# A change to a kernel

A Trainium2 kernel in Tile. Each change is traced through the code before it is run; then its result is given, and at the end why.

## The inputs

From the reference program:

~~~python
D_MODEL = 1024
BATCH = 1
SEQ = 1024
DEPTH = 1
GRID_W = 64
ATT_HEADS = 8
ATT_KV_HEADS = 2
ATT_HEAD_DIM = 64
ATT_WIDTH = ATT_HEADS * ATT_HEAD_DIM
ATT_KV_WIDTH = ATT_KV_HEADS * ATT_HEAD_DIM
ROPE_AXIS_DIM = ATT_HEAD_DIM // 2
ROPE_THETA = 10000.0
Q_BLOCK = 128
HG_HEADS = 4
HG_F_DIM = 128
HG_I_DIM = 128
HG_F_WIDTH = HG_HEADS * HG_F_DIM
HG_WIDTH = HG_HEADS * HG_I_DIM
HG_CHUNK = 64
MIN_FORGET = 1e-6
N_BRANCHES = 2
N_EXPERTS = 16
EC_CAPACITY_FACTOR = 2
EXPERT_FF = 2048
NORM_EPS = 1e-6
IN_SPLITS = (ATT_WIDTH, ATT_KV_WIDTH, ATT_KV_WIDTH,
             HG_F_WIDTH, HG_F_WIDTH, HG_F_WIDTH,
             HG_WIDTH, HG_WIDTH,
             N_BRANCHES * D_MODEL)
IN_WIDTH = sum(IN_SPLITS)
kernel_name = "hybrid_gqa_hgrn2_ecmoe_encoder"
_drawn_inputs = setup_inputs
def setup_inputs(seed: int = 0) -> dict:
    key = jax.random.key(seed)
    ks = jax.random.split(key, 20)
    L, D = DEPTH, D_MODEL
    f32 = jnp.float32
    def nrm(k, shape, fan_in, scale=1.0):
        return jax.random.normal(k, shape, f32) * (scale * fan_in ** -0.5)
    def gain(k, shape):
        return 1.0 + 0.02 * jax.random.normal(k, shape, f32)
    return {
        "x": jax.random.normal(ks[0], (BATCH, SEQ, D), f32),
        "c": jax.random.normal(ks[1], (BATCH, D), f32),
        "ada_w": nrm(ks[2], (L, D, 6 * D), D, 0.5),
        "ada_b": 0.02 * jax.random.normal(ks[3], (L, 6 * D), f32),
        "norm_mix_w": gain(ks[4], (L, D)),
        "norm_ffn_w": gain(ks[5], (L, D)),
        "w_in": nrm(ks[6], (L, D, IN_WIDTH), D),
        "q_norm_w": gain(ks[7], (L, ATT_HEAD_DIM)),
        "k_norm_w": gain(ks[8], (L, ATT_HEAD_DIM)),
        "hg_lower_bounds": jax.random.normal(ks[9], (L, 2, HG_F_WIDTH), f32),
        "hg_norm_w": gain(ks[10], (L, HG_I_DIM)),
        "w_branch_att": nrm(ks[11], (L, ATT_WIDTH, D), ATT_WIDTH),
        "w_branch_hg": nrm(ks[12], (L, HG_WIDTH, D), HG_WIDTH),
        "w_out": nrm(ks[13], (L, D, D), D),
        "w_router": nrm(ks[14], (L, D, N_EXPERTS), D),
        "w_exp_gate": nrm(ks[15], (L, N_EXPERTS, D, EXPERT_FF), D),
        "w_exp_up": nrm(ks[16], (L, N_EXPERTS, D, EXPERT_FF), D),
        "w_exp_down": nrm(ks[17], (L, N_EXPERTS, EXPERT_FF, D), EXPERT_FF),
    }
def setup_inputs(seed=0):
    import zlib
    import numpy as np
    out = dict(_drawn_inputs(seed))
    spreads = {}
    factors = {'ada_b': 4.483,
     'norm_mix_w': 8.0,
     'norm_ffn_w': 8.0,
     'q_norm_w': 8.0,
     'k_norm_w': 8.0,
     'hg_norm_w': 8.0}
    for name, (base, spread) in spreads.items():
        noise = np.random.default_rng([zlib.crc32(name.encode()), seed]).standard_normal(out[name].shape)
        drawn = base * np.exp(spread * noise) if base else spread * noise
        out[name] = __import__('jax').numpy.asarray(drawn.astype(out[name].dtype))
    for name, factor in factors.items():
        out[name] = (out[name] * factor).astype(out[name].dtype)
    return out
~~~

## The kernel

This version passes the check below. Parts that the changes do not touch are left out, as marked.

~~~python
from contextlib import ExitStack, contextmanager
import numpy as np
import concourse.bass as bass
import concourse.tile as tile
from concourse import mybir
from concourse._compat import with_exitstack
F32 = mybir.dt.float32
F32R = mybir.dt.float32r
BF16 = mybir.dt.bfloat16
I32 = mybir.dt.int32
U32 = mybir.dt.uint32
U8 = mybir.dt.uint8
AF = mybir.ActivationFunctionType
ALU = mybir.AluOpType
AX = mybir.AxisListType
PSUM = bass.MemoryType.PSUM
DRAM = bass.MemoryType.DRAM
P = 128
D = 1024
S = 1024
KT = D // P
NT = S // P
HD = 64
FF = 2048
NE = 16
CAP = 128
EPS = 1e-6
# ... lines 28 to 31 left out
def trunk(ctx, tc, t, out, dbg=None):
# ... lines 33 to 45 left out
    def load(dst, src):
        return nc.sync.dma_start(dst, src)
    def store(dst, src):
        return nc.gpsimd.dma_start(dst, src)
    const = ctx.enter_context(tc.tile_pool(name="const", bufs=1))
    dram = ctx.enter_context(tc.tile_pool(name="dram", bufs=1, space=DRAM))
    hpool = ctx.enter_context(tc.tile_pool(name="hpool", bufs=1))
    mix = ctx.enter_context(ExitStack())
    wst = mix.enter_context(tc.tile_pool(name="wst", bufs=1))
# ... lines 55 to 59 left out
    def in_order(*engines):
# ... lines 61 to 64 left out
        prev = {}
        for i in traced[start:]:
            if i.engine in engines:
                if i.engine in prev:
                    tc.add_manual_dep(i, prev[i.engine].name,
                                      mybir.DependencyInfo(mybir.DependencyClass.NoSync, mybir.DependencyReason.DATA))
                prev[i.engine] = i
    def split(src, hi, lo, eng=None):
        first = nc.scalar.copy(hi, src)
        (eng or nc.vector).tensor_tensor(lo, src, hi.bitcast(F32), ALU.subtract)
        return first
    WB = dict(wr=3, wh=4, wl=4)
    def wraw(srcs, kk):
        n = 1024 // kk
        raw = wst.tile([P, kk, n], F32, name="wr", bufs=WB["wr"])
# ... lines 80 to 86 left out
    def wunit(srcs, kk, gain=None):
        return wparts(wraw(srcs, kk), kk, gain)
    def wparts(raw, kk, gain=None):
# ... lines 90 to 92 left out
        hi = wst.tile([P, kk, n], F32R, name="wh", bufs=WB["wh"])
        lo = wst.tile([P, kk, n], F32R, name="wl", bufs=WB["wl"])
        split(raw, hi, lo)
        return hi, lo
    def wcols(w, c0, n, k0=0, kk=KT):
        return w[k0 * P:(k0 + kk) * P, c0:c0 + n].rearrange("(k p) n -> p k n", p=P)
    ident = const.tile([P, P], F32, name="ident")
# ... lines 100 to 102 left out
    mhalf = const.tile([P, 8], F32, name="mhalf")
    nc.gpsimd.memset(mhalf, -0.5)
    def rsqrt(dst, ss, n, scale):
        nc.gpsimd.tensor_scalar(dst, ss, scale, EPS, op0=ALU.mult, op1=ALU.add)
        return nc.gpsimd.tensor_tensor(dst, dst, mhalf[:, :n], ALU.pow)
# ... lines 108 to 116 left out
    def h4(name, shape, dt=F32R):
        return hpool.tile(shape, dt, name=name, tag="H", bufs=16)
    ahead = [h4("ahead", [P, 2, 512], F32) for _ in range(KT)]
    hTh = [[h4("hTh", [P, 2, 512]) for _ in range(4)]]
    hTl = [[h4("hTl", [P, 2, 512]) for _ in range(4)]]
    def xT(parts, n, k):
        return parts[n][k // 2][:, k % 2]
    psA_cm = tc.tile_pool(name="psA", bufs=1, space=PSUM)
    psA = psA_cm.__enter__()
    def ps_g():
        return psA.tile([P, 512], F32, name="g", bufs=2)
    def ps_s():
        return psA.tile([P, 512], F32, name="s", bufs=3)
    def ps_t():
        return psA.tile([P, 512], F32, name="t", bufs=2)
    def ps_o():
        return psA.tile([P, 512], F32, name="o", bufs=1)
    att1_cm = tc.tile_pool(name="att1", bufs=1)
# ... lines 135 to 141 stand in the diff
    def gemm_tok(cb, us, part=range(NT // 2)):
        for i2 in part:
            p = ps_g()
            for r in range(2):
                i = 2 * i2 + r
                n, q = divmod(i, 4)
                for k in range(KT):
                    wh, wl = us[k // 4]
                    xh = xT(hTh, n, k)[:, q * P:(q + 1) * P]
                    xl = xT(hTl, n, k)[:, q * P:(q + 1) * P]
                    o = p[:, r * 256:(r + 1) * 256]
                    nc.tensor.matmul(o, xh, wh[:, k % 4], start=k == 0, stop=False)
                    nc.tensor.matmul(o, xh, wl[:, k % 4], start=False, stop=False)
                    nc.tensor.matmul(o, xl, wh[:, k % 4], start=False, stop=k == KT - 1)
            cb(i2, p.rearrange("p (r n) -> p r n", r=2))
    def gemm_feat(c0, cb):
        wh, wl = wunit([wcols(w_in, c0, P)], KT)
        for n in range(2):
            p = ps_g()
            for k in range(KT):
                nc.tensor.matmul(p, wh[:, k], xT(hTh, n, k), start=k == 0, stop=False)
                nc.tensor.matmul(p, wh[:, k], xT(hTl, n, k), start=False, stop=False)
# ... lines 164 to 169 stand in the diff
    d_sg = dram.tile([2 * D, S], F32, name="d_sg")
    d_oa = dram.tile([512, S], F32, name="d_oa")
    d_oh = dram.tile([512, S], F32, name="d_oh")
    d_mod = dram.tile([6, D], F32, name="d_mod")
    def stage(eng, p, dst, func=AF.Copy):
        s = stg.tile(list(p.shape), F32, name="stg", tag="stg", bufs=2)
        if eng is nc.scalar:
            nc.scalar.activation(s, p, func)
        else:
            nc.vector.tensor_copy(s, p)
        store(dst, s)
    def pair(dst, i2):
        return dst[i2 * 256:(i2 + 1) * 256].rearrange("(r p) n -> p r n", p=P)
    def rope(src, i, nh, j):
        st = att1.tile([P, 2, nh], F32, name="rst", bufs=2)
        sq = att1.tile([P, nh, HD], F32, name="rsq", tag="ra", bufs=2)
        sv = src.rearrange("p (h d) -> p h d", h=nh)
        nc.scalar.activation(sq, sv, AF.Square)
        nc.vector.tensor_reduce(st[:, 0], sq, AX.X, ALU.add)
        rsqrt(st[:, 1], st[:, 0], nh, 1.0 / HD)
        a = att1.tile([P, nh, HD], F32, name="ra", tag="ra", bufs=2)
        b = att1.tile([P, nh, HD], F32, name="rb", bufs=2)
        nc.vector.tensor_tensor(a, sv, rt[:, j, 0, i:i + 1].to_broadcast([P, nh, HD]), ALU.mult)
        s5 = src.rearrange("p (h a e d) -> p h a e d", h=nh, a=2, e=2)
        b5 = b.rearrange("p h (a e d) -> p h a e d", a=2, e=2)
        t5 = rt[:, j, 1, i:i + 1].rearrange("p o (a e d) -> p o a e d", a=2, e=2)
        for e in range(2):
            nc.vector.tensor_tensor(b5[:, :, :, e], s5[:, :, :, 1 - e],
                                    t5[:, :, :, e].to_broadcast([P, nh, 2, 16]), ALU.mult)
        nc.vector.tensor_tensor(a, a, b, ALU.add)
        nc.vector.tensor_tensor(b, a, st[:, 1].to_broadcast([P, nh, HD]) if False else
                                st[:, 1].unsqueeze(2).to_broadcast([P, nh, HD]), ALU.mult)
        return b
    def on_q1(i, p):
        stage(nc.scalar, p, d_q1[i * P:(i + 1) * P])
    def on_kv(i, p):
        b = rope(p[:, 0:P], i, 2, 1)
        kk = att1.tile([P, 2, 2, HD], F32R, name="kk", tag="qs", bufs=2)
        ll = att1.tile([P, 2, HD], F32R, name="ll", bufs=2)
        for e in range(2):
            nc.scalar.copy(kk[:, :, e], b)
        nc.vector.tensor_tensor(ll, b, kk[:, :, 0].bitcast(F32), ALU.subtract)
        q = ps_t()
        for g in range(2):
# ... lines 214 to 220 stand in the diff
    with tc.tile_pool(name="start", bufs=1) as sp:
        rows = sp.tile([P, P], F32, name="rows")
        nc.vector.memset(rows, 0.0)
        for o, n, src in ((nb + 16, 8, t["c"].rearrange("l (r p) -> (l r) p", p=P)),
                          (0, nb, t["ada_b"].rearrange("l (r p) -> (l r) p", p=P)),
                          (nb, 8, t["norm_mix_w"].rearrange("l (r p) -> (l r) p", p=P)),
                          (nb + 8, 8, t["norm_ffn_w"].rearrange("l (r p) -> (l r) p", p=P)),
                          (nb + 24, 8, t["hg_lower_bounds"].rearrange("l b (r p) -> (l b r) p", p=P))):
            nc.scalar.dma_start(rows[o:o + n], src)
        cs = sp.tile([P, 3, NT + 1, 16], F32, name="cs")
        nc.scalar.dma_start(cs, t["rope"])
        qw = sp.tile([P, 2, HD], F32, name="qw")
        nc.scalar.dma_start(qw[:, 0], t["q_norm_w"].to_broadcast([P, HD]))
        nc.scalar.dma_start(qw[:, 1], t["k_norm_w"].to_broadcast([P, HD]))
        p = ps_t()
        nc.tensor.transpose(p[:, :P], rows, ident)
        nc.vector.tensor_copy(cols, p[:, :P])
        xs = {}
        def x_load(i):
            xt = sp.tile([P, D], F32, name="xt", bufs=4)
            load(xt, x[i * P:(i + 1) * P])
# ... lines 242 to 248 stand in the diff
            nc.vector.tensor_scalar(xt, xt, st[:, 1:2], None, op0=ALU.mult)
        def x_turn(i, half):
            xt = xs[i]
            p = ps_s()
            for j in range(4):
                k = half * 4 + j
                nc.tensor.transpose(p[:, j * P:(j + 1) * P], xt[:, k * P:(k + 1) * P], ident)
# ... lines 256 to 259 left out
        park = [att1.tile([P, 2, 512], F32, name="park", tag="qT", bufs=4) for _ in range(2)]
        def x_park(i, p):
            for g in range(2):
                nc.scalar.copy(park[g][:, :, i * P:(i + 1) * P], p[:, 2 * g:2 * g + 2])
        def x_mod(i, half, p=None, eng=None):
            hf = sp.tile([P, 4, P], F32, name="hf", bufs=4)
            for j in range(4):
                k = half * 4 + j
                src = park[j // 2][:, j % 2, i * P:(i + 1) * P] if p is None else p[:, j]
# ... lines 269 to 275 left out
        accs = [sp.tile([P, 2, 512], F32, name="acc", bufs=2) for _ in range(2)]
# ... lines 277 to 281 left out
        def ada_acc(half, k):
            acc, a = accs[half], ada[half, k]
# ... lines 284 to 304 left out
        def first(i, p, ks):
            n, q = divmod(i, 4)
            for k in ks:
                wh, wl = fw[k // 2]
                xh = xT(hTh, n, k)[:, q * P:(q + 1) * P]
                xl = xT(hTl, n, k)[:, q * P:(q + 1) * P]
# ... lines 311 to 329 left out
        with in_order(*ORD):
# ... lines 331 to 389 left out
            for j in range(2):
                for a in range(2):
                    for e in range(2):
# ... lines 393 to 399 left out
                        nc.gpsimd.tensor_tensor(rt[:, j, 0, :, o:o + 16], tab(0), wgt(e), ALU.mult)
                        nc.gpsimd.tensor_tensor(rt[:, j, 1, :, o:o + 16], tab(1 + e), wgt(1 - e), ALU.mult)
            lraw = cols[:, nb + 24:nb + 32]
            sm = sp.tile([P, 3, 8], F32, name="sm")
            nc.vector.tensor_tensor(sm[:, 0], lraw, lraw, ALU.subtract)
            nc.scalar.activation(sm[:, 0], sm[:, 0], AF.Exp)
            nc.vector.reciprocal(sm[:, 1], sm[:, 0])
            nc.vector.tensor_tensor(sm[:, 2], sm[:, 0], sm[:, 1], ALU.mult)
            nc.vector.tensor_tensor(lb, sm[:, 2], sm[:, 2], ALU.subtract)
            nc.vector.tensor_scalar(omlb, lb, -1.0, 1.0, op0=ALU.mult, op1=ALU.add)
        for i in range(4):
            first_out(i, fp[i])
        for i in range(4, NT):
            with tc.issue_after(xm[XM[i - 4]].ins):
                x_norm(i)
            for half in range(2):
                x_mod(i, half, x_turn(i, half))
        for i in range(4, NT):
# ... lines 418 to 507 stand in the diff
    def gemm_z(h):
        for j in range(3):
            r0 = (3 * h + j) * P
            gemm_feat(zcols[j] + h * P,
                      lambda n, p, r0=r0: stage(nc.scalar, p, d_zq[r0:r0 + P, n * 512:(n + 1) * 512]))
    def gemm_hi(o):
        gemm_tok(lambda i2, p: stage(nc.scalar, p, pair(d_hi[:, o:o + 256], i2)), wtok(C_HI + o))
    def gemm_hg(o):
        gemm_tok(lambda i2, p: stage(nc.scalar, p, pair(d_hg[:, o:o + 256], i2)), wtok(C_HG + o))
    with tc.tile_pool(name="hg", bufs=1) as hp:
        masks = hp.tile([P, 6, 4, P], U8, name="masks")
        m32 = hp.tile([P, 6, P], I32, name="m32", tag="tmp", bufs=1)
        load(m32, t["masks"])
        for c in range(4):
            nc.vector.tensor_copy(masks[:, :, c], m32)
        hgw = hp.tile([P, P], F32, name="hgw")
        load(hgw, t["hg_norm_w"].to_broadcast([P, P]))
        def tl(name, shape=None, bufs=1):
            return hp.tile(shape or [P, S], F32, name=name, bufs=bufs)
# ... lines 527 to 530 left out
        def scores(q, f, k, A):
# ... lines 532 to 534 left out
            for li, L in enumerate(LEVELS):
                km = tl("km", bufs=2)
                nc.scalar.copy(km.rearrange("p (b h l) -> p b h l", h=2, l=L), diag(k, L))
                for g in range(2):
                    s = ps_s()
                    for c in range(4):
                        sl = slice((g * 4 + c) * P, (g * 4 + c + 1) * P)
# ... lines 542 to 545 left out
                    else:
                        for b in range(P // L):
                            j0, i0 = b * L, (b ^ 1) * L
# ... lines 549 to 560 left out
        def states(h, d, k, T, v):
            St = tl(f"S{d}", [P, NT, P])
            order = list(range(NT)) if d == 0 else list(range(NT - 1, -1, -1))
            prev = None
            for g in (range(2) if d == 0 else (1, 0)):
# ... lines 566 to 572 left out
                for c in (range(4) if d == 0 else range(3, -1, -1)):
# ... lines 574 to 583 left out
                    prev = nx
            return St
        def head1(h):
# ... lines 587 to 609 left out
            for g in range(2):
                sl = slice(g * 512, (g + 1) * 512)
# ... lines 612 to 621 left out
            for g in range(2):
                po = ps_o()
                for c in range(4):
                    cc = 4 * g + c
                    w = po[:, c * P:(c + 1) * P]
                    sl = slice(cc * P, (cc + 1) * P)
# ... lines 628 to 634 left out
        def head2(h, o):
# ... lines 636 to 642 left out
            st = tl("st", [P, 2, NT], 2)
# ... lines 644 to 676 left out
    with tc.tile_pool(name="mg", bufs=1) as mp:
        def mod_row(j, fin):
            acc = mp.tile([P, D], F32, name="acc")
            for k in range(KT):
                a = wst.tile([P, D], F32, name="wr", bufs=WB["wr"])
# ... lines 682 to 691 left out
            for n in range(2):
                sl = slice(n * 512, (n + 1) * 512)
# ... lines 694 to 703 left out
        def part(j):
            b, k = divmod(j, 4)
            r = wst.tile([P, S], F32, name="wr", bufs=WB["wr"])
            load(r, (d_oa, d_oh)[b][k * P:(k + 1) * P])
            for z, n in zip(parts[b], ("och", "ocl")):
                z.append(mp.tile([P, S], F32R, name=n, bufs=8))
# ... lines 710 to 713 left out
        for d in range(KT):
            for b in range(2):
                r0 = b * D + d * P
# ... lines 717 to 725 left out
        for dp in range(4):
            wa = wunit([wcols(w_att, dp * 256, 256, 0, 4)], 4)
            wb = wunit([wcols(w_hg, dp * 256, 256, 0, 4)], 4)
            for dd in range(2):
                d = 2 * dp + dd
                for n in range(2):
                    sl = slice(n * 512, (n + 1) * 512)
# ... lines 733 to 735 left out
                    for b, (wh, wl) in enumerate((wa, wb)):
                        hi, lo = parts[b]
                        p = ps_s()
                        for k in range(4):
                            w1 = wh[:, k, dd * P:(dd + 1) * P]
                            w2 = wl[:, k, dd * P:(dd + 1) * P]
                            nc.tensor.matmul(p, w1, hi[k][:, sl], start=k == 0, stop=False)
                            nc.tensor.matmul(p, w1, lo[k][:, sl], start=False, stop=False)
                            nc.tensor.matmul(p, w2, hi[k][:, sl], start=False, stop=k == 3)
                        nc.vector.tensor_tensor(m[:, b], sg[:, b], p, ALU.mult)
                    nc.vector.tensor_tensor(m[:, 0], m[:, 0], m[:, 1], ALU.add)
                    for r in range(4):
                        split(m[:, 0, r * P:(r + 1) * P], mh[4 * n + r][:, d], ml[4 * n + r][:, d])
    tk = ctx.enter_context(tc.tile_pool(name="tk", bufs=1, side="right"))
    idx = tk.tile([P, NE], I32, name="idx")
    tw = tk.tile([P, NE], F32, name="tw")
    EP = 32
    ta = tk.tile([P, NT, EP], F32, name="ta")
    nc.gpsimd.memset(ta, 0.0)
# ... lines 755 to 764 stand in the diff
    nc.vector.tensor_scalar(lower, lowf, 0.0, None, op0=ALU.is_gt)
    onesb = tk.tile([P, P], BF16, name="onesb")
    nc.vector.memset(onesb, 1.0)
    PADS = (1, 2, 4, 1)
    acc8 = [tk.tile([P, 2, n + NT, NE], BF16, name=f"acc{n}_{j}") for j, n in enumerate(PADS)]
    for n, z in zip(PADS, acc8):
        nc.vector.memset(z[:, :, 0:n], 0.0)
    m2 = acc8[0][:, :, 1:]
    tq = tk.tile([P, NT, NE, 5], BF16, name="tq")
# ... lines 774 to 781 stand in the diff
            sl = slice(8 * j, 8 * j + 8)
            nc.vector.max(v[:, sl], w)
# ... lines 784 to 792 stand in the diff
            n *= 2
            st = n // 4
# ... lines 795 to 816 stand in the diff
        load(wr, w_rt.rearrange("(k p) e -> p k e", p=P))
        mc = mp.tile([2 * KT, P], F32, name="mc")
        load(mc, d_mod[3:5].rearrange("j (k p) -> (j k) p", p=P))
        p = ps_t()
        nc.tensor.transpose(p[:, :2 * KT], mc, ident[:2 * KT, :2 * KT])
        nc.scalar.copy(mcT, p[:, :2 * KT])
# ... lines 823 to 833 stand in the diff
                    k = 4 * g + c
                    nc.tensor.transpose(p[:, c * P:(c + 1) * P], xa[:, k * P:(k + 1) * P], ident)
                nc.scalar.copy(hT[:, 4 * g:4 * g + 4], p.rearrange("p (c n) -> p c n", c=4))
            p = ps_o()
            for k in range(KT):
                nc.tensor.matmul(p[:, :NE], hT[:, k], wr[:, k], start=k == 0, stop=k == KT - 1)
            return p[:, :NE]
        def route(i):
            st = mp.tile([P, 8], F32, name="st", bufs=2)
# ... lines 843 to 864 stand in the diff
            for i in range(NT):
                p = ps_g()
                o = p[:, :n]
                for k in range(KT):
                    wh, wl = us[k // kk]
                    xh, xl = mh[i][:, k], ml[i][:, k]
                    nc.tensor.matmul(o, xh, wh[:, k % kk], start=k == 0, stop=False)
                    nc.tensor.matmul(o, xh, wl[:, k % kk], start=False, stop=False)
                    nc.tensor.matmul(o, xl, wh[:, k % kk], start=False, stop=k == KT - 1)
# ... lines 874 to 888 stand in the diff
    nc.tensor.transpose(p[:, :EP], th[0:EP, 0:1].to_broadcast([EP, P]), ident[:EP, :EP])
    av = ta[:, :, :NE]
    tb = p[:, None, :NE].to_broadcast([P, NT, NE])
    nc.vector.tensor_tensor(m2[:, 0], av, tb, ALU.is_gt)
    nc.vector.tensor_tensor(m2[:, 1], av, tb, ALU.is_equal)
    for j in range(3):
        w = 1 << j
        nc.vector.tensor_tensor(acc8[j + 1][:, :, PADS[j + 1]:], acc8[j][:, :, w:], acc8[j][:, :, :NT], ALU.add)
    pre = acc8[3]
    nc.vector.tensor_tensor(pre[:, 1, 0:NT], pre[:, 1, 0:NT], pre[:, 0, NT:NT + 1].to_broadcast([P, NT, NE]), ALU.add)
    pp = ps_t()
    nc.tensor.matmul(pp[:, :2 * NT * NE], lower, m2, start=True, stop=False)
# ... lines 901 to 911 stand in the diff
        return
    ex = ctx.enter_context(tc.tile_pool(name="ex", bufs=1))
    g2b = ex.tile([P, D], F32, name="g2b")
    load(g2b, d_mod[5:6].to_broadcast([P, D]))
    psE = ctx.enter_context(tc.tile_pool(name="psE", bufs=1, space=PSUM))
    wg_, wu_, wd_ = (t[n].rearrange("l e a b -> (l e) a b") for n in ("w_exp_gate", "w_exp_up", "w_exp_down"))
    NR = ER + 16 + E3
    cnt = [0]
    held, ahead = [], []
    def eunit(src):
        shape = [P] + list(src.shape)[1:]
        j = cnt[0] if cnt[0] < NR else cnt[0] - len(ahead)
        c = j % NR
        if NR <= cnt[0] < NR + len(ahead):
            raw = ahead[cnt[0] - NR]
# ... lines 927 to 933 stand in the diff
            load(raw, src)
        cnt[0] += 1
# ... lines 936 to 962 stand in the diff
        nc.vector.tensor_tensor(oh, slots[:, None, :].to_broadcast([P, NT, P]),
                                slot[:, :, e:e + 1].to_broadcast([P, NT, P]), ALU.is_equal)
        pi = psE.tile([P, 512], F32, name="tp", bufs=2)
        for i in range(NT):
            nc.tensor.matmul(pi[:, 0:5], oh[:, i], tq[:, i, e], start=i == 0, stop=i == NT - 1)
        fr = ex.tile([P, 1], F32, name="fr", bufs=2)
        nc.vector.tensor_reduce(fr, pi[:, 3:5], AX.X, ALU.add)
        held.append(nc.vector.tensor_copy(idx[:, e:e + 1], fr).ins)
        nc.vector.tensor_reduce(tw[:, e:e + 1], pi[:, 0:3], AX.X, ALU.add)
        xg = ex.tile([P, D], F32, name="xg", tag="xg", bufs=2)
# ... lines 973 to 975 left out
    def down(e, f, hT, py):
        hh, hl = hT
        for kk in range(4):
            wh, wl = eunit(dunit(e, (f * 4 + kk) * P))
            for n in range(2):
                sl = slice(n * 512, (n + 1) * 512)
                nc.tensor.matmul(py[:, n], hh[:, kk], wh[:, 0, sl], start=f == 0 and kk == 0, stop=False)
# ... lines 983 to 989 stand in the diff
            nc.gpsimd.indirect_dma_start(out=out, out_offset=bass.IndirectOffsetOnAxis(ap=idx[:, e:e + 1], axis=0),
                                         in_=ye, in_offset=None, compute_op=ALU.add)
    def gunit(e, w, f, k0):
# ... lines 993 to 1001 stand in the diff
        xparts = trans(pick(0), KT, "x")
    pending = None
    for e in range(NE):
        xh, xl = xparts
        py = psE.tile([P, 2, 512], F32, name="py", bufs=1) if e == 0 else None
        for f in range(4):
            if f == 1 and e + 1 < NE:
                xg = pick(e + 1)
            if f == 3 and e + 1 < NE:
                xparts = trans(xg, KT, "x")
            pp = []
            for w in (wg_, wu_):
                p = psE.tile([P, 512], F32, name="pg", bufs=4)
                for k0 in range(0, KT, 2):
                    wh, wl = eunit(gunit(e, w, f, k0))
# ... lines 1017 to 1025 left out
            hT = trans(hd, 4, "h")
# ... lines 1027 to 1029 left out
                py = psE.tile([P, 2, 512], F32, name="py", bufs=1)
# ... lines 1031 to 1033 left out
def constants():
# ... lines 1035 to 1042 left out
    rope = np.concatenate([tab[:, :, 0].reshape(3, NT, P, 16), tab[:, :P, 1].reshape(3, 1, P, 16)], axis=1)
# ... lines 1044 to 1065 left out
~~~

## The check

Each version is built for the chip and then run in the instruction-level simulator with its race detector on. The run must end, and the outputs must be finite and agree with the reference within bounds. A version can fail by a data race, a semaphore race, a deadlock, NaN or inf, wrong values, a read of memory that it has not written, or a refusal by the build. The simulator fills memory that was never written with NaN and refuses most reads of bytes that still belong to an earlier tile. Tile gives a tile its slot at its first write; tiles of one tag take their slots in the order in which the code first writes them, while other ready work may be reordered; a deadlock over slots is found when the kernel is built.

## Change 1, to the kernel above

~~~diff
--- before.py
+++ after.py
@@ -135,7 +135,10 @@
     att1 = att1_cm.__enter__()
     rt = att1.tile([P, 2, 2, NT, HD], F32, name="rt")
     kT = att1.tile([P, 2, S], F32R, name="kT")
-    kl = att1.tile([P, S], F32R, name="kl")
+    kl = att1.tile([HD + 1, 2, S], F32R, name="kl")
+    nc.vector.memset(kl[HD:HD + 1].bitcast(F32), 1.0)
+    onesr = att1.tile([P, HD], F32R, name="onesr")
+    nc.vector.memset(onesr.bitcast(F32), 1.0)
     vv = att1.tile([P, NT, 2, P], F32R, name="vv")
     def wtok(c0):
         return [wunit([wcols(w_in, c0, 256, k0, 4)], 4) for k0 in (0, 4)]
@@ -164,6 +167,7 @@
                 nc.tensor.matmul(p, wl[:, k], xT(hTh, n, k), start=False, stop=k == KT - 1)
             cb(n, p)
     d_q1 = dram.tile([S, 256], F32, name="d_q1")
+    d_mx = dram.tile([8, S], F32, name="d_mx")
     d_zq = dram.tile([12 * P, S], F32, name="d_zq")
     d_hi = dram.tile([S, 512], F32, name="d_hi")
     d_hg = dram.tile([S, 512], F32, name="d_hg")
@@ -214,7 +218,8 @@
             nc.tensor.transpose(q[:, g * P:(g + 1) * P], kk[:, g].bitcast(F32), ident)
         nc.tensor.transpose(q[:, 2 * P:3 * P], ll.bitcast(F32), ident)
         nc.scalar.copy(kT[:, :, i * P:(i + 1) * P], q[:, 0:2 * P].rearrange("p (g n) -> p g n", g=2))
-        nc.scalar.copy(kl[:, i * P:(i + 1) * P], q[:, 2 * P:3 * P])
+        for g in range(2):
+            nc.scalar.copy(kl[0:HD, g, i * P:(i + 1) * P], q[g * HD:(g + 1) * HD, 2 * P:3 * P])
         vs = p[:, P:2 * P].rearrange("p (g d) -> p g d", g=2)
         nc.scalar.copy(vv[:, i, :, 0:HD], vs)
         nc.vector.tensor_tensor(vv[:, i, :, HD:P], vs, vv[:, i, :, 0:HD].bitcast(F32), ALU.subtract)
@@ -242,7 +247,7 @@
             xs[i] = xt
         def x_norm(i):
             xt = xs[i]
-            sq = sp.tile([P, D], BF16, name="sq", bufs=1)
+            sq = att1.tile([P, D], BF16, name="sq", tag="qs", bufs=2)
             st = sp.tile([P, 2], F32, name="st", bufs=2)
             nc.scalar.activation(sq, xt, AF.Square, accum_out=st[:, 0:1])
             rsqrt(st[:, 1:2], st[:, 0:1], 1, 1.0 / D)
@@ -418,90 +423,119 @@
             p = ps_g()
             first(i, p, range(KT))
             first_out(i, p)
-    def new_q():
-        return [att1.tile([P, S], F32R, name="qT", bufs=4) for _ in range(4)]
-    def on_q(g, qT, i, src):
-        b = rope(src, i, 4, 0)
-        qs = att1.tile([P, 4, 2, HD], F32R, name="qs", tag="qs", bufs=2)
-        nc.scalar.copy(qs[:, :, g], b)
-        nc.vector.tensor_tensor(qs[:, :, 1 - g], b, qs[:, :, g].bitcast(F32), ALU.subtract)
+    def new_q(n):
+        return [att1.tile([P, S], F32R, name="qT", bufs=4) for _ in range(n)]
+    def on_q(qT, i, src):
+        nh = len(qT)
+        b = rope(src, i, nh, 0)
+        qs = att1.tile([P, nh, 2, HD], F32R, name="qs", tag="qs", bufs=2)
+        nc.scalar.copy(qs[:, :, 0], b)
+        nc.vector.tensor_tensor(qs[:, :, 1], b, qs[:, :, 0].bitcast(F32), ALU.subtract)
         q = ps_t()
-        for h in range(4):
+        for h in range(nh):
             nc.tensor.transpose(q[:, h * P:(h + 1) * P], qs[:, h].bitcast(F32), ident)
-        for h in range(4):
+        for h in range(nh):
             nc.scalar.copy(qT[h][:, i * P:(i + 1) * P], q[:, h * P:(h + 1) * P])
-    qT0 = new_q()
+    qT0 = new_q(4)
     def on_q0(i2, p):
         for r in range(2):
-            on_q(0, qT0, 2 * i2 + r, p[:, r])
+            on_q(qT0, 2 * i2 + r, p[:, r])
     gemm_tok(on_q0, wtok(C_AQ))
     with tc.tile_pool(name="att2", bufs=1) as ap:
-        def attend(g, qT):
-            for hp in range(2):
-                of = ap.tile([P, S], F32, name="of", tag="of", bufs=2)
-                for hh in range(2):
-                    h = 2 * hp + hh
-                    for qp in range(NT // 2):
-                        Pt, rb = [], None
-                        rbp = ap.tile([HD, 256], F32, name="rb", bufs=2)
-                        for r in range(2):
-                            i = 2 * qp + r
-                            pt = ap.tile([P, S], F32, name="pt", bufs=3)
-                            mx = ap.tile([P, 8], F32, name="mx", bufs=3)
-                            ss = []
-                            for n in range(2):
-                                s = ps_s()
-                                nc.tensor.matmul(s, qT[h][:, i * P:(i + 1) * P], kT[:, g, n * 512:(n + 1) * 512],
-                                                 start=True, stop=False)
-                                nc.tensor.matmul(s, qT[h][g * HD:(g + 1) * HD, i * P:(i + 1) * P],
-                                                 kl[g * HD:(g + 1) * HD, n * 512:(n + 1) * 512], start=False, stop=True)
-                                nc.vector.tensor_reduce(mx[:, n:n + 1], s, AX.X, ALU.max)
-                                ss.append(s)
-                            nc.vector.tensor_scalar(mx[:, 2:3], mx[:, 0:1], mx[:, 1:2], -0.125, op0=ALU.max, op1=ALU.mult)
-                            for n in range(2):
-                                nc.scalar.activation(pt[:, n * 512:(n + 1) * 512], ss[n], AF.Exp, bias=mx[:, 2:3],
-                                                     scale=0.125, accum_out=mx[:, 3 + n:4 + n])
-                            nc.vector.tensor_tensor(mx[:, 5:6], mx[:, 3:4], mx[:, 4:5], ALU.add)
-                            nc.vector.reciprocal(mx[:, 6:7], mx[:, 5:6])
-                            Pt.append((pt, mx))
-                        q = ps_t()
-                        for r in range(2):
-                            nc.tensor.transpose(q[0:HD, r * P:(r + 1) * P], Pt[r][1][:, 6:7].to_broadcast([P, HD]), ident)
-                        nc.scalar.copy(rbp, q[0:HD, 0:256])
-                        o = ps_o()
-                        for kh in range(2):
-                            Th = ap.tile([P, 4, 2, P], F32R, name="Th", bufs=2)
-                            Tl = ap.tile([P, 4, 2, P], F32R, name="Tl", bufs=2)
-                            for r in range(2):
-                                q = ps_t()
-                                for k in range(4):
-                                    kk = kh * 4 + k
-                                    nc.tensor.transpose(q[:, k * P:(k + 1) * P], Pt[r][0][:, kk * P:(kk + 1) * P], ident)
-                                qv = q.rearrange("p (k n) -> p k n", k=4)
-                                nc.scalar.copy(Th[:, :, r], qv)
-                                nc.vector.tensor_tensor(Tl[:, :, r], qv, Th[:, :, r].bitcast(F32), ALU.subtract)
-                            for k in range(4):
-                                kk = kh * 4 + k
-                                if kk:
-                                    nc.tensor.matmul(o[0:HD, 0:256], vv[:, kk, g, 0:HD], Tl[:, k].rearrange("p r n -> p (r n)"),
-                                                     start=False, stop=False)
-                                nc.tensor.matmul(o[:, 0:256], vv[:, kk, g], Th[:, k].rearrange("p r n -> p (r n)"),
-                                                 start=kk == 0, stop=kk == KT - 1)
-                                if not kk:
-                                    nc.tensor.matmul(o[0:HD, 0:256], vv[:, kk, g, 0:HD], Tl[:, k].rearrange("p r n -> p (r n)"),
-                                                     start=False, stop=False)
-                        ot = ap.tile([HD, 256], F32, name="ot", bufs=2)
-                        nc.scalar.copy(ot, o[HD:P, 0:256])
-                        nc.vector.tensor_tensor(ot, o[0:HD, 0:256], ot, ALU.add)
-                        nc.vector.tensor_tensor(of[hh * HD:(hh + 1) * HD, qp * 256:(qp + 1) * 256], ot, rbp, ALU.mult)
-                store(d_oa[(2 * g + hp) * P:(2 * g + hp + 1) * P], of)
-        attend(0, qT0)
-        qT1 = new_q()
-        for i in range(NT):
-            qr = att1.tile([P, 256], F32, name="qr", bufs=1)
-            load(qr, d_q1[i * P:(i + 1) * P])
-            on_q(1, qT1, i, qr)
-        attend(1, qT1)
+        def shift(j, g, q):
+            mx = ap.tile([P, NT, 2], F32, name="mx", bufs=2)
+            qm = ap.tile([HD + 1, S], F32R, name="qm", bufs=2)
+            nc.gpsimd.tensor_copy(qm[0:HD], q[0:HD])
+            yield qm
+            for i in range(NT):
+                for n in range(2):
+                    s = ps_t()
+                    nc.tensor.matmul(s, q[:, i * P:(i + 1) * P], kT[:, g, n * 512:(n + 1) * 512], start=True, stop=True)
+                    nc.vector.tensor_reduce(mx[:, i, n:n + 1], s, AX.X, ALU.max)
+                    yield
+            m1 = ap.tile([P, NT], F32, name="m1", bufs=2)
+            nc.vector.tensor_reduce(m1, mx, AX.X, ALU.max)
+            p = ps_t()
+            nc.tensor.transpose(p[0:NT, 0:P], m1, ident)
+            mr = ap.tile([NT, P], F32R, name="mr", bufs=2)
+            nc.scalar.mul(mr, p[0:NT, 0:P], -1.0)
+            store(d_mx[j:j + 1].rearrange("o (i n) -> (o i) n", n=P), mr.bitcast(F32))
+            load(qm[HD:HD + 1].bitcast(F32), d_mx[j:j + 1])
+            yield
+        def attend(g, q, qm, r0):
+            for n in range(2):
+                sl = slice(n * 512, (n + 1) * 512)
+                o = ps_o()
+                acc, prev = None, []
+                def values(k, Th, Tl):
+                    lo = lambda: nc.tensor.matmul(o[0:HD], vv[:, k, g, 0:HD], Tl, start=False, stop=False)
+                    if k:
+                        lo()
+                    nc.tensor.matmul(o, vv[:, k, g], Th, start=k == 0, stop=k == KT - 1)
+                    if not k:
+                        lo()
+                for k in range(KT):
+                    s = ps_s()
+                    nc.tensor.matmul(s, kT[:, g, k * P:(k + 1) * P], q[:, sl], start=True, stop=False)
+                    nc.tensor.matmul(s, kl[:, g, k * P:(k + 1) * P], qm[:, sl], start=False, stop=True)
+                    E = ap.tile([P, 512], F32, name="E", bufs=3)
+                    nc.scalar.activation(E, s, AF.Exp, scale=0.125)
+                    Th = ap.tile([P, 512], F32R, name="Th", bufs=3)
+                    Tl = ap.tile([P, 512], F32R, name="Tl", bufs=3)
+                    split(E, Th, Tl)
+                    if acc is None:
+                        acc = E
+                    else:
+                        a = ap.tile([P, 512], F32, name="sum", bufs=2)
+                        nc.gpsimd.tensor_tensor(a, acc, E, ALU.add)
+                        acc = a
+                    prev.append((k, Th, Tl))
+                    if k >= LAG:
+                        values(*prev.pop(0))
+                    yield
+                while prev:
+                    values(*prev.pop(0))
+                ah = ap.tile([P, 512], F32R, name="ah", tag="Th", bufs=3)
+                al = ap.tile([P, 512], F32R, name="al", tag="Tl", bufs=3)
+                split(acc, ah, al, nc.gpsimd)
+                t = ps_t()
+                nc.tensor.matmul(t[0:HD], onesr, ah, start=True, stop=False)
+                nc.tensor.matmul(t[0:HD], onesr, al, start=False, stop=True)
+                ot = ap.tile([HD, 512], F32, name="ot", bufs=2)
+                nc.scalar.copy(ot, o[HD:P])
+                nc.vector.tensor_tensor(ot, o[0:HD], ot, ALU.add)
+                rc = ap.tile([P, 512], F32, name="rc", tag="sum", bufs=2)[0:HD]
+                nc.vector.reciprocal(rc, t[0:HD])
+                nc.vector.tensor_tensor(ot, ot, rc, ALU.mult)
+                store(d_oa[r0:r0 + HD, sl], ot)
+        LAG = 1
+        heads = [(0, h) for h in range(4)] + [(1, h) for h in range(4)]
+        qTs = list(qT0)
+        def more_q():
+            c0 = (len(qTs) - 4) * HD
+            qT = new_q(2)
+            qTs.extend(qT)
+            for i in range(NT):
+                qr = att1.tile([P, P], F32, name="qr", bufs=2)
+                load(qr, d_q1[i * P:(i + 1) * P, c0:c0 + P])
+                on_q(qT, i, qr)
+                yield
+                yield
+        def start(j):
+            it = shift(j, heads[j][0], qTs[j])
+            return next(it), it
+        qm, it = start(0)
+        for _ in it:
+            pass
+        for j, (g, h) in enumerate(heads):
+            nxt = start(j + 1) if j + 1 < len(heads) else (None, iter(()))
+            side = more_q() if j in (2, 4) else iter(())
+            for _ in attend(g, qTs[j], qm, j * HD):
+                next(nxt[1], None)
+                next(side, None)
+            for _ in nxt[1]:
+                pass
+            qm = nxt[0]
     att1_cm.__exit__(None, None, None)
     dbg_out("oa", d_oa)
     zcols = [C_HQ, C_ZF, C_ZB]
@@ -755,10 +789,10 @@
     iop = tk.tile([P, 1], F32, name="iop")
     nc.gpsimd.iota(iop, pattern=[[1, 1]], base=0, channel_multiplier=1, allow_small_or_imprecise_dtypes=True)
     mcT = tk.tile([P, 2 * KT], F32, name="mcT")
-    slots = tk.tile([P, P], F32, name="slots")
+    slots = tk.tile([P, P], BF16, name="slots")
     nc.gpsimd.iota(slots, pattern=[[1, P]], base=0, channel_multiplier=0, allow_small_or_imprecise_dtypes=True)
     def k8(name, shape=None, bufs=1):
-        return tk.tile(shape or [P, P], F32, name=name, bufs=bufs)
+        return (ex1 if name in ("w8c", "v8c", "m8c", "r8c") else tk).tile(shape or [P, P], F32, name=name, bufs=bufs)
     lowf = k8("w8", [P, P], 2)
     nc.gpsimd.iota(lowf, pattern=[[1, P]], base=0, channel_multiplier=-1, allow_small_or_imprecise_dtypes=True)
     lower = tk.tile([P, P], BF16, name="lowb")
@@ -774,8 +808,8 @@
     nc.vector.tensor_copy(tq[:, :, :, 3], iop[:, 0:1].unsqueeze(2).to_broadcast([P, NT, NE]))
     for i in range(NT):
         nc.vector.memset(tq[:, i, :, 4], float(P * i))
-    def sort8(i0, n):
-        w, v = k8("w8", [P, n * EP], 2), k8("v8", [P, n * EP], 2)
+    def sort8(i0, n, s=""):
+        w, v = k8("w8" + s, [P, n * EP], 2), k8("v8" + s, [P, n * EP], 2)
         nc.vector.transpose(w, ta[:, i0:i0 + n].rearrange("p i e -> p (i e)"))
         c = n * EP // 8
         for j in range(c):
@@ -784,9 +818,9 @@
             if j + 1 < c:
                 nc.vector.match_replace(w, v[:, sl], w, -1.0)
         return v
-    def merge8(a, b, r, final=False):
+    def merge8(a, b, r, final=False, s=""):
         n = a.shape[1]
-        m = k8("m8", bufs=2)
+        m = k8("m8" + s, bufs=2)
         nc.vector.tensor_tensor(m[:r, :n], a, b[:, ::-1], ALU.max)
         if n < CAP:
             nc.vector.tensor_tensor(m[:r, n:2 * n], a, b[:, ::-1], ALU.min)
@@ -795,22 +829,24 @@
         else:
             st = n // 2
         while st and not final:
-            o = k8("r8", bufs=4) if st == 1 else k8("m8", bufs=2)
+            o = k8("r8" + s, bufs=2 if s else 3) if st == 1 else k8("m8" + s, bufs=2)
             mv, ov = (z[:r, :n].rearrange("p (b h l) -> p b h l", h=2, l=st) for z in (m, o))
             nc.vector.tensor_tensor(ov[:, :, 0], mv[:, :, 0], mv[:, :, 1], ALU.max)
             nc.vector.tensor_tensor(ov[:, :, 1], mv[:, :, 0], mv[:, :, 1], ALU.min)
             m = o
             st //= 2
         return m[:, :n]
-    def tops(i0, n):
-        v = sort8(i0, n)
-        v = merge8(v[0:64], v[64:128], 64)
-        return merge8(v[0:32], v[32:64], 32)[0:32]
+    def tops(i0, n, s=""):
+        v = sort8(i0, n, s)
+        v = merge8(v[0:64], v[64:128], 64, s=s)
+        return merge8(v[0:32], v[32:64], 32, s=s)[0:32]
     best = {}
     ER, E3, EB, YB = 7, 3, 5, 1
+    X2 = dict(er3=E3, ye=YB, xh=2, xl=2)
+    X2_TAGS = ("er3", "er3", "er3", "ye", "xh", "xl", "xh", "xl")
     exr = ctx.enter_context(tc.tile_pool(name="exr", bufs=1, side="right"))
     with tc.tile_pool(name="wo", bufs=1, side="right") as mp:
-        x2 = [mp.tile([P, D], F32, name="x2", bufs=NT) for _ in range(NT)]
+        x2 = [exr.tile([P, D], F32, name="x2", tag=tag, bufs=X2[tag]) for tag in X2_TAGS]
         for i in range(NT):
             load(x2[i], x[i * P:(i + 1) * P])
         wr = mp.tile([P, KT, NE], F32, name="wrt")
@@ -823,11 +859,13 @@
         p = ps_o()
         for k in range(KT):
             nc.tensor.matmul(p[:, :NE], mcT[:, k:k + 1].to_broadcast([P, P]), wr[:, k], start=k == 0, stop=k == KT - 1)
+        scb = mp.tile([P, D], F32, name="scb")
+        load(scb, d_mod[4:5].to_broadcast([P, D]))
         c0 = mp.tile([P, NE], F32, name="c0")
         nc.scalar.copy(c0, p[:, :NE])
         nc.vector.tensor_tensor(wr, wr, mcT[:, KT:].unsqueeze(2).to_broadcast([P, KT, NE]), ALU.mult)
         def logits(xa):
-            hT = mp.tile([P, KT, P], F32, name="hT2", bufs=2)
+            hT = mp.tile([P, KT, P], F32, name="hT2", bufs=1)
             for g in range(2):
                 p = ps_t()
                 for c in range(4):
@@ -843,22 +881,32 @@
             xi = x2[i]
             store(out[i * P:(i + 1) * P], xi)
             h2 = mp.tile([P, D], F32, name="h2", bufs=2)
-            nc.scalar.activation(h2, xi, AF.Square, accum_out=st[:, 0:1])
-            rsqrt(st[:, 1:2], st[:, 0:1], 1, 1.0 / D)
             p = logits(xi)
+            nc.scalar.activation(h2[:, 512:], xi[:, 512:], AF.Square, scale=SQD, accum_out=st[:, 5:6])
+            nc.gpsimd.tensor_scalar(st[:, 1:2], sq8[:, i:i + 1], st[:, 5:6], EPS, op0=ALU.add, op1=ALU.add)
+            nc.gpsimd.tensor_tensor(st[:, 1:2], st[:, 1:2], mhalf[:, 0:1], ALU.pow)
             lg = mp.tile([P, 2, NE], F32, name="lg", bufs=2)
             nc.vector.scalar_tensor_tensor(lg[:, 0], p, st[:, 1:2], c0, op0=ALU.mult, op1=ALU.add)
             nc.vector.tensor_reduce(st[:, 2:3], lg[:, 0], AX.X, ALU.max, negate=True)
-            nc.scalar.activation(lg[:, 1], lg[:, 0], AF.Exp, bias=st[:, 2:3], accum_out=st[:, 3:4])
+            first5.append(nc.scalar.activation(lg[:, 1], lg[:, 0], AF.Exp, bias=st[:, 2:3], accum_out=st[:, 3:4]).ins)
             nc.vector.reciprocal(st[:, 4:5], st[:, 3:4])
             nc.vector.tensor_scalar(ta[:, i, :NE], lg[:, 1], st[:, 4:5], None, op0=ALU.mult)
-            nc.scalar.mul(h2, xi, st[:, 1:2])
+            if i < NT - 2:
+                nc.vector.scalar_tensor_tensor(h2, xi, st[:, 1:2], scb, op0=ALU.mult, op1=ALU.mult)
+            else:
+                nc.scalar.mul(h2, xi, st[:, 1:2])
+                nc.gpsimd.tensor_tensor(h2, h2, scb, ALU.mult)
             store(d_h2[i * P:(i + 1) * P], h2)
             nc.scalar.copy(tq[:, i, :, 0], ta[:, i, :NE])
             r = mp.tile([P, 2, NE], F32, name="rr", bufs=2)
             for j in range(2):
-                nc.gpsimd.tensor_tensor(r[:, j], ta[:, i, :NE] if j == 0 else r[:, 0], tq[:, i, :, j], ALU.subtract)
+                sub = nc.gpsimd.tensor_tensor(r[:, j], ta[:, i, :NE] if j == 0 else r[:, 0], tq[:, i, :, j], ALU.subtract)
                 nc.scalar.copy(tq[:, i, :, j + 1], r[:, j])
+            first5.append(sub.ins)
+        SQD = 1.0 / 32
+        assert SQD * SQD * D == 1
+        first5 = []
+        sq8 = mp.tile([P, NT], F32, name="sq8")
         for c0_, kk in ((0, 4), (256, 4), (512, 2)):
             n = 1024 // kk
             us = [wunit([wcols(w_out, c0_, n, k0, kk)], kk, g1b[:, c0_:c0_ + n]) for k0 in range(0, KT, kk)]
@@ -874,15 +922,20 @@
                 sl = slice(c0_, c0_ + n)
                 with tc.high_priority(400):
                     nc.vector.tensor_tensor(x2[i][:, sl], x2[i][:, sl], o, ALU.add)
+                    if c0_ == 256:
+                        junk = mp.tile([P, 512], F32, name="junk", tag="hT2", bufs=1)
+                        nc.scalar.activation(junk, x2[i][:, :512], AF.Square, scale=SQD, accum_out=sq8[:, i:i + 1])
                     if c0_ == 512:
                         route(i)
                 if c0_ == 512:
-                    if i in (1, 3, 5):
-                        v = tops(i - 1, 2)
-                        best[0] = v if i == 1 else merge8(best[0], v, 32)[0:32]
+                    if i % 2 == 0:
+                        v = tops(i - 1, 2) if i else tops(0, 1)
+                        best[0] = merge8(best[0], v, 32)[0:32] if i else v
         mix.close()
         ex1 = ctx.enter_context(tc.tile_pool(name="ex1", bufs=1))
-    m = merge8(best[0], tops(6, 2), 32, True)
+    with tc.high_priority(60):
+        v = tops(7, 1, "c")
+    m = merge8(best[0], v, 32, True)
     th = k8("th", [P, EP])
     nc.vector.tensor_reduce(th[0:EP, 0:1], m[0:EP], AX.X, ALU.min)
     p = ps_t()
@@ -901,11 +954,12 @@
     nc.tensor.matmul(pp[:, :2 * NT * NE], onesb, pre[:, :, 0:NT], start=False, stop=True)
     pos = pp[:, :2 * NT * NE].rearrange("p (g i e) -> p g i e", g=2, e=NE)
     BIG = 4096.0
-    slot = k8("slot", [P, NT, NE])
-    s1 = k8("s1", [P, NT, NE])
+    slot = ex1.tile([P, NT, NE], BF16, name="slot")
+    s1 = ex1.tile([P, NT, NE], F32, name="s1")
     nc.vector.scalar_tensor_tensor(s1, pos[:, 1], -BIG, m2[:, 1], op0=ALU.add, op1=ALU.mult)
-    nc.vector.scalar_tensor_tensor(slot, pos[:, 0], -BIG, m2[:, 0], op0=ALU.add, op1=ALU.mult)
-    nc.vector.scalar_tensor_tensor(slot, slot, BIG, s1, op0=ALU.add, op1=ALU.add)
+    s0 = ex1.tile([P, NT, NE], F32, name="s0")
+    nc.vector.scalar_tensor_tensor(s0, pos[:, 0], -BIG, m2[:, 0], op0=ALU.add, op1=ALU.mult)
+    nc.vector.scalar_tensor_tensor(slot, s0, BIG, s1, op0=ALU.add, op1=ALU.add)
     psA_cm.__exit__(None, None, None)
     dbg_out("h2", d_h2)
     if stop == "D":
@@ -927,7 +981,7 @@
         elif c < ER:
             raw = exr.tile(shape, F32, name="er", bufs=ER)
         elif c >= ER + 16:
-            raw = ex.tile(shape, F32, name="er3", bufs=E3)
+            raw = exr.tile(shape, F32, name="er3", tag="er3", bufs=E3)
         else:
             raw = h4("er2", shape, F32)
         if not NR <= cnt[0] < NR + len(ahead):
@@ -936,27 +990,31 @@
         hi = ex1.tile(shape, F32R, name="eh", bufs=EB)
         lo = ex1.tile(shape, F32R, name="el", bufs=EB)
         with ExitStack() as es:
-            if cnt[0] <= 24:
+            if cnt[0] <= EB:
+                es.enter_context(tc.issue_after(first5[-2]))
+                es.enter_context(tc.issue_after(first5[-1]))
+            if 3 < cnt[0] <= 24:
                 es.enter_context(tc.issue_after(held[0]))
             if EB < cnt[0] <= 24:
-                es.enter_context(tc.issue_after(held[2]))
-            split(raw, hi, lo)
+                es.enter_context(tc.issue_after(held[8]))
+            split(raw, hi, lo, nc.gpsimd if cnt[0] <= 3 else None)
         return hi, lo
     def trans(src, n, tag):
-        hi = ex.tile([P, n, P], F32R, name=tag + "h", tag=tag + "h", bufs=2)
-        lo = ex.tile([P, n, P], F32R, name=tag + "l", tag=tag + "l", bufs=2)
+        pool = exr if tag == "x" else ex
+        hi = pool.tile([P, n, P], F32R, name=tag + "h", tag=tag + "h", bufs=2)
+        lo = pool.tile([P, n, P], F32R, name=tag + "l", tag=tag + "l", bufs=2)
         for g in range(0, n, 4):
             p = psE.tile([P, 4, P], F32, name="tp", bufs=2)
             for c in range(4):
                 nc.tensor.transpose(p[:, c], src[:, (g + c) * P:(g + c + 1) * P], ident)
             if tag == "x":
-                u = ex.tile([P, 4, P], F32, name="u", bufs=1)
                 for c in range(4):
                     k = g + c
-                    nc.scalar.activation(u[:, c], p[:, c], AF.Identity, bias=mcT[:, k:k + 1],
-                                         scale=mcT[:, KT + k:KT + k + 1])
-                p = u
-            held.append(split(p, hi[:, g:g + 4], lo[:, g:g + 4]).ins)
+                    held.append(nc.scalar.activation(hi[:, k], p[:, c], AF.Identity, bias=mcT[:, k:k + 1], scale=1.0).ins)
+                    nc.vector.scalar_tensor_tensor(lo[:, k], p[:, c], mcT[:, k:k + 1], hi[:, k].bitcast(F32),
+                                                   op0=ALU.add, op1=ALU.subtract)
+            else:
+                split(p, hi[:, g:g + 4], lo[:, g:g + 4])
         return hi, lo
     def pick(e):
         oh = ex.tile([P, NT, P], BF16, name="oh", bufs=1)
@@ -983,7 +1041,7 @@
                 nc.tensor.matmul(py[:, n], hh[:, kk], wl[:, 0, sl], start=False, stop=False)
                 nc.tensor.matmul(py[:, n], hl[:, kk], wh[:, 0, sl], start=False, stop=f == 3 and kk == 3)
         if f == 3:
-            ye = ex.tile([P, D], F32, name="ye", tag="ye", bufs=YB)
+            ye = exr.tile([P, D], F32, name="ye", tag="ye", bufs=YB)
             for n in range(2):
                 sl = slice(n * 512, (n + 1) * 512)
                 nc.vector.scalar_tensor_tensor(ye[:, sl], py[:, n], tw[:, e:e + 1], g2b[:, sl], op0=ALU.mult, op1=ALU.mult)
@@ -993,9 +1051,9 @@
         return w[e, k0 * P:(k0 + 2) * P, f * 512:(f + 1) * 512].rearrange("(k p) n -> p k n", p=P)
     def dunit(e, r0):
         return wd_[e, r0:r0 + P].rearrange("(k p) n -> p k n", p=P)
-    for tag, n, src in (("xh", 2, gunit(0, wu_, 2, 4)), ("xl", 2, gunit(0, wu_, 2, 6)), ("ye", YB, dunit(0, 4 * P)),
+    for tag, n, src in (("ye", YB, gunit(0, wu_, 2, 4)), ("xh", 2, gunit(0, wu_, 2, 6)), ("xl", 2, dunit(0, 4 * P)),
                         ("xg", 2, dunit(0, 5 * P))):
-        a = ex.tile([P] + list(src.shape)[1:], F32, name="ahead", tag=tag, bufs=n)
+        a = (exr if tag in X2 else ex).tile([P] + list(src.shape)[1:], F32, name="ahead", tag=tag, bufs=n)
         load(a, src)
         ahead.append(a)
     with tc.high_priority(300):
~~~

### Trace

1. Hunks, in order.
- att1: `kl` becomes `[65, 2, 1024]` F32R with row 64 set to 1.0; `onesr` is new.
- `d_mx` is a new DRAM tile `[8, S]`.
- `on_kv` writes `kl` per group.
- `x_norm`: `sq` moves to att1 tag "qs".
- Attention is rewritten: `new_q`, `on_q`, `shift`, `attend`, `more_q` and the head loop, over ps_s, ps_t, ps_o and tags qT, qm, E, Th, Tl, sum.
- `slots` goes to BF16; `k8` picks a pool; `sort8`, `merge8`, `tops` take a suffix; "r8" has 3 bufs.
- `x2` goes to exr tags er3, ye, xh, xl; `scb`, `sq8`, `junk`, `first5` are new; `route` changes; the top-k blocks are regrouped.
- `slot`, `s1`, `s0` sit in ex1.
- `eunit`, `trans`, `ye` and the `ahead` list change pools, engines and order edges.

2. Are the operands of the score matmul consistent? `qs[:, :, 0]` holds hi and `[:, :, 1]` lo, so qT rows 0-63 are q hi and 64-127 q lo, for both groups. `kk[:, :, e]` copies b for e = 0 and 1, so kT rows hold k hi twice. The first matmul gives (qhi+qlo)·khi. `kl[:, g]` has 65 rows, k lo plus ones; `qm` has 65 rows, q hi plus the negated max. The sum is the full score minus the row max, with K = 65 on both sides and start partition 0 on both.

3. Who writes all 65 rows of each? kl row 64 comes from the memset over both g and all S; rows 0-63 come from `nc.scalar.copy(kl[0:HD, g, ...], q[g * HD:(g + 1) * HD, 2 * P:3 * P])`. The transposed `ll` has partitions (g d), so g=1 reads 64-127 and writes 0-63. qm rows 0-63 come from `nc.gpsimd.tensor_copy(qm[0:HD], q[0:HD])`, SBUF to SBUF, and row 64 from `load(qm[HD:HD + 1].bitcast(F32), d_mx[j:j + 1])`. That load is traced after the store to the same row, and Tile orders the DRAM tile.

4. Shift layout: `m1` is [query in block, i]; its transpose gives `[i, query]`, and "(o i) n" puts it at column i*128+n, the query index of `q[:, sl]`. The max leaves out the k lo term and is rounded to F32R. Does that matter? The shift is constant per query and enters numerator and `acc` alike, so it cancels; the exponent can exceed 0 only slightly. No overflow arises.

5. Is the value group legal? k=0: the full `o` with start=True, then `lo` on rows 0-63. k=1..6: lo, then full. k=7: lo, then full with stop. The only start clears both halves first. LAG=1: at k=1, values(0) is issued; after k=7 the while loop issues values(7). Result: o[0:64] + o[64:128], times the reciprocal of the ones matmul over split `acc`. `t[0:HD]` repeats the sum on 64 rows. The vector ops each read at most one PSUM tensor. Store rows `j * HD` equal the old (4g+h)*64.

6. Slots in attend. E has 3: E0 is held as `acc` until the gpsimd add at k=1, and E3 needs only E0. "sum" has 2: a_k reads a_{k-1}; `rc` takes the slot of a6, freed by a7. Th and Tl have 3: the live pair is k-1 and k, and `ah` follows Th7. ps_t tiles (shift's s and p, on_q's q, t) each drain into something that asks for no later ps_t. No cycle.

7. Head loop: is each qT complete before it is read? attend yields 8 per half, 16 in all. `more_q` yields twice per block, so call 15 runs block 7. At j=2, c0=0 gives heads 4 and 5, in the slots of heads 0 and 1, whose reads are all traced earlier. `start(4)` is called at j=3, after those 16 calls. At j=4, c0=(6-4)*64=128 gives heads 6 and 7, in the slots of 2 and 3; `start(6)` comes at j=5. qm has 2 slots: head j+1 takes that of j-1, already finished. The 16 shift yields run beside attend, and the final `for _ in nxt[1]` runs the tail.

8. "qs" tag: sq is 1024 BF16 = 2048 bytes, qs is 4*2*64*4 = 2048. `sq` has no reader. The order of calls inside `in_order` is left out; what shows is x_norm(4..7) after the first_out calls of blocks 0-3, all forward in the trace.

9. F32R bytes written through F32 views: 1.0 is exact, and the row from `mr` was rounded by the write to an F32R tile. The Trainium skill does not say whether a build check looks at the producer's dtype; this stays a residual doubt.

10. Does the regrouped top-k cover all blocks? i=0: tops(0,1); i=2: blocks 1,2; i=4: 3,4; i=6: 5,6; then tops(7,1,"c"). For n=1, w is [128,32], c=4, 32 sorted values per row; the merges give 64, then 128 = CAP columns. For n=2: 64, 128, then the best 128. "r8" with 3: best, A, B live; C reuses A, whose reader is earlier. "r8c" needs 2. `ex1` exists before the "c" call, and the conditional touches it only for those names.

11. The route norm: at c0_=256 columns 0-511 of x2 are finished and `sq8` gets the sum of (x/32)²; at 512 the rest goes to st column 5. Their sum is the mean square, since 1024/1024 = 1; EPS is added, then pow -0.5. `junk` shares the single hT2 slot, all eight before the first logits. `first5`, `SQD`, `sq8` are bound before any call of `route`.

12. Modulation: `scb` is d_mod row 4, the row that mcT[:, KT:] held. h2 is stored already scaled, and `trans` uses scale=1.0 with bias row 3; lo is (p + bias) - hi, one PSUM input. Counted once, then. The logits path multiplies wr as before.

13. BF16 slots: 0..127 are exact and 4096 is exact; tie positions from 128 on round to values no smaller than 128, so they match no slot. s0 and s1 stay F32.

14. x2 tags: er3 3, ye 1, xh 2, xl 2 = 8 slots of 4096 bytes, as large as their later users. `ahead` keeps its sources in order, only tags shift. ye's ahead tile is unit 26, before the first ye result; the xh and xl aheads are 27 and 28. Sources imply down lags gate/up by one f, so all are read by f=2, before the next trans at f=3. The exact call lines are left out.

15. Order edges: held is [idx copy, 8 activations], so `held[8]` is the last of the x trans, and exists before unit 6. Units 1-3 subtract on gpsimd after `first5[-1]`; the exp is `first5[-2]` on ACT. All edges point backward in the trace.

16. Space after wo: removed u 2048, slot and s1 1024, one r8 512, slots half 256 = 3840. Added in ex1: w8c 256, v8c 256, m8c 1024, r8c 1024, slot 256, s1 512, s0 512 = 3840. Moves between ex and exr cancel. In wo, scb's 4096 replaces one hT2. During start, kl and onesr add 4352 and sq gives back 2048; that pool total cannot be formed.

17. Weighing: no fault was met. The riskiest access is the matmul reading row 64 of qm, filled through DRAM; `load(qm[HD:HD + 1].bitcast(F32), d_mx[j:j + 1])`, traced before attend of that head, closes it. What remains is a build check on F32R producers or start-phase space. The forecast is a pass.

Verdict before the run: it passes the check (chance of passing: 77 in 100).

### Result

The version passed the check.

## Why change 1 passed

A near version deadlocked:

~~~text
DeadlockException: Deadlock detected!
Tile qT_2353 (needed by I-2380, InstTensorCopy from kernel.py::437) is waiting for a slot of tag 'qT' (without tag= or offset=, a tile's tag is its name) of pool 'att1' (bufs=4); all of that tag's slots are held by qT_1000, qT_2350, qT_2351, qT_2352.
Tile t_2426 (needed by I-2427, InstMatmult from kernel.py::435) is waiting for a slot of tag 't' (without tag= or offset=, a tile's tag is its name) of pool 'psA' (bufs=2); all of that tag's slots are held by t_2372, t_2399.
[cut]
~~~

From that version to this one:

~~~diff
--- before.py
+++ after.py
@@ -424,17 +424,18 @@
             first(i, p, range(KT))
             first_out(i, p)
-    def new_q():
-        return [att1.tile([P, S], F32R, name="qT", bufs=4) for _ in range(4)]
+    def new_q(n):
+        return [att1.tile([P, S], F32R, name="qT", bufs=4) for _ in range(n)]
     def on_q(qT, i, src):
-        b = rope(src, i, 4, 0)
-        qs = att1.tile([P, 4, 2, HD], F32R, name="qs", tag="qs", bufs=2)
+        nh = len(qT)
+        b = rope(src, i, nh, 0)
+        qs = att1.tile([P, nh, 2, HD], F32R, name="qs", tag="qs", bufs=2)
         nc.scalar.copy(qs[:, :, 0], b)
         nc.vector.tensor_tensor(qs[:, :, 1], b, qs[:, :, 0].bitcast(F32), ALU.subtract)
         q = ps_t()
-        for h in range(4):
+        for h in range(nh):
             nc.tensor.transpose(q[:, h * P:(h + 1) * P], qs[:, h].bitcast(F32), ident)
-        for h in range(4):
+        for h in range(nh):
             nc.scalar.copy(qT[h][:, i * P:(i + 1) * P], q[:, h * P:(h + 1) * P])
-    qT0 = new_q()
+    qT0 = new_q(4)
     def on_q0(i2, p):
         for r in range(2):
@@ -510,14 +511,17 @@
         LAG = 1
         heads = [(0, h) for h in range(4)] + [(1, h) for h in range(4)]
-        qTs = {0: qT0}
+        qTs = list(qT0)
+        def more_q():
+            c0 = (len(qTs) - 4) * HD
+            qT = new_q(2)
+            qTs.extend(qT)
+            for i in range(NT):
+                qr = att1.tile([P, P], F32, name="qr", bufs=2)
+                load(qr, d_q1[i * P:(i + 1) * P, c0:c0 + P])
+                on_q(qT, i, qr)
+                yield
+                yield
         def start(j):
-            g, h = heads[j]
-            if g not in qTs:
-                qTs[g] = new_q()
-                for i in range(NT):
-                    qr = att1.tile([P, 256], F32, name="qr", bufs=1)
-                    load(qr, d_q1[i * P:(i + 1) * P])
-                    on_q(qTs[g], i, qr)
-            it = shift(j, g, qTs[g][h])
+            it = shift(j, heads[j][0], qTs[j])
             return next(it), it
         qm, it = start(0)
@@ -526,6 +530,8 @@
         for j, (g, h) in enumerate(heads):
             nxt = start(j + 1) if j + 1 < len(heads) else (None, iter(()))
-            for _ in attend(g, qTs[g][h], qm, (4 * g + h) * HD):
+            side = more_q() if j in (2, 4) else iter(())
+            for _ in attend(g, qTs[j], qm, j * HD):
                 next(nxt[1], None)
+                next(side, None)
             for _ in nxt[1]:
                 pass
~~~

The place most easily broken is the "qT" tag, with `bufs=4` and eight head tiles. In the near version `start(3 + 1)` runs while head 3 is still to be attended: it calls `new_q()` for four tiles and writes all of them through `on_q`. The message shows qT_2350 to qT_2352 in slots beside qT_1000, and qT_2353 waiting. The held old tile must be head 3's, since the readers of heads 0 to 2 are all written earlier; its matmuls in `attend(3)` are written after the four copies into the new tiles. Those later matmuls cannot all come first: the copy into qT_2353 waits for a slot, its transpose tile keeps a "t" slot, and t_2426 finds both "t" slots held by t_2372 and t_2399. `attend` writes a "t" tile of its own at the end of each half, after t_2426 in the code, and its `rc` comes before the "sum" tiles of head 3's second half, so that half cannot finish.

In the passing version `side = more_q() if j in (2, 4) else iter(())` asks for two tiles at a time. At j=2 heads 0 and 1 have no later reader in the code; `start(3)` writes only head 3's `qm` copy before the side runs, and the rest of that shift, written beside the side, reads `qTs[3]`, whose slot the side does not need. At j=4, heads 2 and 3 are finished. So `new_q(2)` always finds two slots whose readers are all written earlier. The rule, that a tile takes a slot at its first write in code order, comes from the check's statement; the message names the tags.

The trace in hindsight. Step 7 decided it: it pairs heads 4 and 5 with the slots of 0 and 1, and 6 and 7 with those of 2 and 3, and finds every reader earlier; step 6 closes the "t" tag. The count in step 7, of 16 yields of `attend` against 8 blocks of two yields, holds on recount. Steps 8 and 14 rested partly on left-out lines. The pass settles for the build and the simulator the doubts of step 9 on F32R producers and of step 16 on start-phase space; it says nothing of the chip.

To carry over. When a rotating tag holds fewer slots than the tiles in use over a loop, check at each new allocation that every reader of the tile whose slot it takes is written earlier in the code than the new tile's first write.
